# Row-broadcast DMA loads from DRAM scratch issued one source row at a time (normalisation factors, softmax weights, sample-step probabilities)

A Trainium2 kernel in Tile, reviewed for correctness before it was run.

## The reference

~~~python
import math
import jax
import jax.numpy as jnp
from jax import lax
import numpy as np
D_MODEL = 1024
BATCH = 1
SEQ = 1024
DEPTH = 1
DEC_BATCH = 8
DEC_SEQ = 1
PAST_LEN = 8192
PAGE_SIZE = 128
H_A = 8
HD_A = 64
D_A = H_A * HD_A
A_PATTERNS = ((128, 1), (512, 4), (2048, 16))
W_A = 2048
A_BLOCK = 128
H_B = 8
KV_B = 2
HD_B = 64
D_B = H_B * HD_B
W_B = 128
H_C = 4
HD_C = 128
D_C = H_C * HD_C
N_MEM = 256
NUM_BUCKETS = 32
MAX_DISTANCE = 2048
EPS = 1e-6
IN_SIZES = (D_A, D_A, D_A, D_A,
            D_B, KV_B * HD_B, KV_B * HD_B, D_B,
            D_C, D_C,
            D_MODEL, D_MODEL, D_MODEL)
IN_WIDTH = sum(IN_SIZES)
kernel_name = "hybrid_dilated_swa_memory_decoder_step"
def rms_norm(x, g):
    xf = x.astype(jnp.float32)
    y = xf * lax.rsqrt(jnp.mean(xf * xf, axis=-1, keepdims=True) + EPS)
    return (y * g.astype(jnp.float32)).astype(x.dtype)
def t5_bucket(dist):
    n = jnp.maximum(dist, 0)
    max_exact = NUM_BUCKETS // 2
    nf = jnp.maximum(n, 1).astype(jnp.float32)
    large = max_exact + (jnp.log(nf / max_exact) / math.log(MAX_DISTANCE / max_exact)
                         * (NUM_BUCKETS - max_exact)).astype(jnp.int32)
    return jnp.where(n < max_exact, n, jnp.minimum(large, NUM_BUCKETS - 1))
def heads(t, n, hd, g=None):
    t = t.reshape(t.shape[:-1] + (n, hd))
    return t if g is None else rms_norm(t, g)
def masked_softmax_stats(logits, mask):
    logits = jnp.where(mask, logits, -jnp.inf)
    m = jnp.max(logits, axis=-1, keepdims=True)
    p = jnp.exp(logits - m)
    s = jnp.sum(p, axis=-1, keepdims=True)
    return p / s, (m + jnp.log(s))[..., 0]
def sink_softmax(logits, mask, sink):
    logits = jnp.where(mask, logits, -jnp.inf)
    sink = sink.astype(jnp.float32)
    m = jnp.maximum(jnp.max(logits, axis=-1, keepdims=True), sink)
    p = jnp.exp(logits - m)
    return p / (jnp.sum(p, axis=-1, keepdims=True) + jnp.exp(sink - m))
def combine_by_denominator(outs, lses):
    wts = jax.nn.softmax(jnp.stack(lses, 0), axis=0)
    return jnp.einsum('gbsh,gbshe->bshe', wts, jnp.stack(outs, 0))
def dilated_attn_prompt(q, k, v, table_a):
    b, s, h, e = q.shape
    scale = HD_A ** -0.5
    outs, lses = [], []
    for w, d in A_PATTERNS:
        nb = w // d
        L = s // d
        c = math.gcd(L, A_BLOCK)
        nblk = L // c
        def strided(t):
            return t.reshape(b, L, d, h, e).transpose(0, 2, 1, 3, 4)
        qs = strided(q).reshape(b, d, nblk, c, h, e)
        pad = ((0, 0), (0, 0), (nb, 0), (0, 0), (0, 0))
        kp = jnp.pad(strided(k), pad)
        vp = jnp.pad(strided(v), pad)
        idx = jnp.arange(nblk)[:, None] * c + jnp.arange(c + nb)[None, :]
        kb = kp[:, :, idx]
        vb = vp[:, :, idx]
        logits = jnp.einsum('bdnqhe,bdnshe->bdnhqs', qs, kb,
                            preferred_element_type=jnp.float32) * scale
        rel = jnp.arange(c)[:, None] + nb - jnp.arange(c + nb)[None, :]
        bias = table_a[t5_bucket(rel * d)].astype(jnp.float32).transpose(2, 0, 1)
        mask = ((rel >= 0) & (rel <= nb))[None] & (idx >= nb)[:, None, :]
        p, lse = masked_softmax_stats(logits + bias, mask[None, None, :, None])
        o = jnp.einsum('bdnhqs,bdnshe->bdnqhe', p, vb.astype(jnp.float32))
        outs.append(o.reshape(b, d, L, h, e).transpose(0, 2, 1, 3, 4).reshape(b, s, h, e))
        lses.append(lse.transpose(0, 1, 2, 4, 3).reshape(b, d, L, h)
                    .transpose(0, 2, 1, 3).reshape(b, s, h))
    return combine_by_denominator(outs, lses)
def dilated_attn_sample(q, k_all, v_all, table_a):
    b, t, h, e = q.shape
    scale = HD_A ** -0.5
    wb = k_all.shape[1] - t
    qidx = wb + jnp.arange(t)
    outs, lses = [], []
    for w, d in A_PATTERNS:
        nb = w // d
        steps = jnp.arange(nb + 1)
        idx = qidx[:, None] - steps[None, :] * d
        safe = jnp.maximum(idx, 0)
        kg = k_all[:, safe]
        vg = v_all[:, safe]
        logits = jnp.einsum('bqhe,bqshe->bhqs', q, kg,
                            preferred_element_type=jnp.float32) * scale
        bias = table_a[t5_bucket(steps * d)].astype(jnp.float32).T[:, None, :]
        p, lse = masked_softmax_stats(logits + bias, (idx >= 0)[None, None])
        outs.append(jnp.einsum('bhqs,bqshe->bqhe', p, vg.astype(jnp.float32)))
        lses.append(lse.transpose(0, 2, 1))
    return combine_by_denominator(outs, lses)
def swa_sink_prompt(q, k, v, table_b, sinks):
    b, s, h, e = q.shape
    g = h // KV_B
    c = W_B
    nblk = s // c
    qb = q.reshape(b, nblk, c, KV_B, g, e)
    def band(t):
        tp = jnp.pad(t, ((0, 0), (c, 0), (0, 0), (0, 0))).reshape(b, nblk + 1, c, KV_B, e)
        return jnp.concatenate([tp[:, :-1], tp[:, 1:]], axis=2)
    kb, vb = band(k), band(v)
    logits = jnp.einsum('bnqhgd,bnshd->bnhgqs', qb, kb,
                        preferred_element_type=jnp.float32) * (HD_B ** -0.5)
    rel = jnp.arange(c)[:, None] + c - jnp.arange(2 * c)[None, :]
    bias = table_b[t5_bucket(rel)].astype(jnp.float32).transpose(2, 0, 1).reshape(KV_B, g, c, 2 * c)
    kpos_ok = (jnp.arange(nblk)[:, None] * c + jnp.arange(2 * c)[None, :]) >= c
    mask = ((rel >= 0) & (rel < W_B))[None] & kpos_ok[:, None, :]
    p = sink_softmax(logits + bias, mask[None, :, None, None], sinks.reshape(KV_B, g)[:, :, None, None])
    o = jnp.einsum('bnhgqs,bnshd->bnqhgd', p, vb.astype(jnp.float32))
    return o.reshape(b, s, h, e)
def swa_sink_sample(q, k_all, v_all, table_b, sinks):
    b, t, h, e = q.shape
    g = h // KV_B
    wb = k_all.shape[1] - t
    rel = (wb + jnp.arange(t))[:, None] - jnp.arange(wb + t)[None, :]
    mask = (rel >= 0) & (rel < W_B)
    qg = q.reshape(b, t, KV_B, g, e)
    logits = jnp.einsum('bqhgd,bshd->bhgqs', qg, k_all,
                        preferred_element_type=jnp.float32) * (HD_B ** -0.5)
    bias = table_b[t5_bucket(rel)].astype(jnp.float32).transpose(2, 0, 1).reshape(KV_B, g, t, wb + t)
    p = sink_softmax(logits + bias, mask, sinks.reshape(KV_B, g)[:, :, None, None])
    o = jnp.einsum('bhgqs,bshd->bqhgd', p, v_all.astype(jnp.float32))
    return o.reshape(b, t, h, e)
def mem_attn(q, mk, mv):
    logits = jnp.einsum('bqhd,bmhd->bhqm', q, mk,
                        preferred_element_type=jnp.float32) * (HD_C ** -0.5)
    p = jax.nn.softmax(logits, axis=-1)
    return jnp.einsum('bhqm,bmhd->bqhd', p, mv.astype(jnp.float32))
def mem_kv(mem, mem_ln_g, w_mem_kv, gk_c):
    mk, mv = jnp.split(rms_norm(mem, mem_ln_g) @ w_mem_kv, 2, axis=-1)
    return heads(mk, H_C, HD_C, gk_c), heads(mv, H_C, HD_C)
def layer_in(x, ln_g, w_in, gq_a, gk_a, gq_b, gk_b, gq_c):
    h = rms_norm(x, ln_g)
    pts = np.cumsum(IN_SIZES)[:-1].tolist()
    qa, ka, va, za, qb, kb, vb, zb, qc, zc, ga, gb, gc = jnp.split(h @ w_in, pts, axis=-1)
    qa = heads(qa, H_A, HD_A, gq_a)
    ka = heads(ka, H_A, HD_A, gk_a)
    va = heads(va, H_A, HD_A)
    qb = heads(qb, H_B, HD_B, gq_b)
    kb = heads(kb, KV_B, HD_B, gk_b)
    vb = heads(vb, KV_B, HD_B)
    qc = heads(qc, H_C, HD_C, gq_c)
    return qa, ka, va, za, qb, kb, vb, zb, qc, zc, ga, gb, gc
def layer_out(x, oa, ob, oc, za, zb, zc, ga, gb, gc, w_br_a, w_br_b, w_br_c, w_out):
    def branch(o, z, w):
        y = o.reshape(z.shape).astype(jnp.float32) * jax.nn.silu(z.astype(jnp.float32))
        return y.astype(x.dtype) @ w
    m = (jax.nn.sigmoid(ga) * branch(oa, za, w_br_a)
         + jax.nn.sigmoid(gb) * branch(ob, zb, w_br_b)
         + jax.nn.sigmoid(gc) * branch(oc, zc, w_br_c))
    return x + m @ w_out
def setup_inputs(seed: int = 0) -> dict:
    key = jax.random.key(seed)
    ks = jax.random.split(key, 32)
    f32 = jnp.float32
    def nrm(k, shape, scale=1.0):
        return jax.random.normal(k, shape, f32) * scale
    wa_buf = min(W_A, PAST_LEN)
    wb_buf = min(W_B, PAST_LEN)
    return {
        "x_prompt": nrm(ks[0], (BATCH, SEQ, D_MODEL)),
        "x_sample": nrm(ks[1], (DEC_BATCH, DEC_SEQ, D_MODEL)),
        "mem_prompt": nrm(ks[2], (BATCH, N_MEM, D_MODEL)),
        "cache_a_k": nrm(ks[3], (DEPTH, DEC_BATCH, wa_buf, H_A, HD_A)),
        "cache_a_v": nrm(ks[4], (DEPTH, DEC_BATCH, wa_buf, H_A, HD_A)),
        "cache_b_k": nrm(ks[5], (DEPTH, DEC_BATCH, wb_buf, KV_B, HD_B)),
        "cache_b_v": nrm(ks[6], (DEPTH, DEC_BATCH, wb_buf, KV_B, HD_B)),
        "cache_mem_k": nrm(ks[7], (DEPTH, DEC_BATCH, N_MEM, H_C, HD_C)),
        "cache_mem_v": nrm(ks[8], (DEPTH, DEC_BATCH, N_MEM, H_C, HD_C)),
        "rel_bias": nrm(ks[9], (NUM_BUCKETS, H_A + H_B), 0.5),
        "ln_g": 1.0 + nrm(ks[10], (DEPTH, D_MODEL), 0.05),
        "w_in": nrm(ks[11], (DEPTH, D_MODEL, IN_WIDTH), D_MODEL ** -0.5),
        "gq_a": 1.0 + nrm(ks[12], (DEPTH, HD_A), 0.05),
        "gk_a": 1.0 + nrm(ks[13], (DEPTH, HD_A), 0.05),
        "gq_b": 1.0 + nrm(ks[14], (DEPTH, HD_B), 0.05),
        "gk_b": 1.0 + nrm(ks[15], (DEPTH, HD_B), 0.05),
        "gq_c": 1.0 + nrm(ks[16], (DEPTH, HD_C), 0.05),
        "gk_c": 1.0 + nrm(ks[17], (DEPTH, HD_C), 0.05),
        "sinks_b": nrm(ks[18], (DEPTH, H_B), 0.5),
        "mem_ln_g": 1.0 + nrm(ks[19], (DEPTH, D_MODEL), 0.05),
        "w_mem_kv": nrm(ks[20], (DEPTH, D_MODEL, 2 * D_C), D_MODEL ** -0.5),
        "w_br_a": nrm(ks[21], (DEPTH, D_A, D_MODEL), D_A ** -0.5),
        "w_br_b": nrm(ks[22], (DEPTH, D_B, D_MODEL), D_B ** -0.5),
        "w_br_c": nrm(ks[23], (DEPTH, D_C, D_MODEL), D_C ** -0.5),
        "w_out": nrm(ks[24], (DEPTH, D_MODEL, D_MODEL), D_MODEL ** -0.5),
    }
def reference(x_prompt, x_sample, mem_prompt, cache_a_k, cache_a_v, cache_b_k, cache_b_v,
              cache_mem_k, cache_mem_v, rel_bias, ln_g, w_in, gq_a, gk_a, gq_b, gk_b, gq_c, gk_c,
              sinks_b, mem_ln_g, w_mem_kv, w_br_a, w_br_b, w_br_c, w_out):
    table_a = rel_bias[:, :H_A]
    table_b = rel_bias[:, H_A:]
    xp, xs = x_prompt, x_sample
    pa_k, pa_v, pb_k, pb_v, pm_k, pm_v = [], [], [], [], [], []
    sa_k, sa_v, sb_k, sb_v = [], [], [], []
    for l in range(DEPTH):
        qa, ka, va, za, qb, kb, vb, zb, qc, zc, ga, gb, gc = layer_in(
            xp, ln_g[l], w_in[l], gq_a[l], gk_a[l], gq_b[l], gk_b[l], gq_c[l])
        mk, mv = mem_kv(mem_prompt, mem_ln_g[l], w_mem_kv[l], gk_c[l])
        oa = dilated_attn_prompt(qa, ka, va, table_a)
        ob = swa_sink_prompt(qb, kb, vb, table_b, sinks_b[l])
        oc = mem_attn(qc, mk, mv)
        xp = layer_out(xp, oa, ob, oc, za, zb, zc, ga, gb, gc,
                       w_br_a[l], w_br_b[l], w_br_c[l], w_out[l])
        pa_k.append(ka[:, -W_A:])
        pa_v.append(va[:, -W_A:])
        pb_k.append(kb[:, -W_B:])
        pb_v.append(vb[:, -W_B:])
        pm_k.append(mk)
        pm_v.append(mv)
        qa, ka, va, za, qb, kb, vb, zb, qc, zc, ga, gb, gc = layer_in(
            xs, ln_g[l], w_in[l], gq_a[l], gk_a[l], gq_b[l], gk_b[l], gq_c[l])
        ka_all = jnp.concatenate([cache_a_k[l], ka], axis=1)
        va_all = jnp.concatenate([cache_a_v[l], va], axis=1)
        kb_all = jnp.concatenate([cache_b_k[l], kb], axis=1)
        vb_all = jnp.concatenate([cache_b_v[l], vb], axis=1)
        oa = dilated_attn_sample(qa, ka_all, va_all, table_a)
        ob = swa_sink_sample(qb, kb_all, vb_all, table_b, sinks_b[l])
        oc = mem_attn(qc, cache_mem_k[l], cache_mem_v[l])
        xs = layer_out(xs, oa, ob, oc, za, zb, zc, ga, gb, gc,
                       w_br_a[l], w_br_b[l], w_br_c[l], w_out[l])
        sa_k.append(ka)
        sa_v.append(va)
        sb_k.append(kb)
        sb_v.append(vb)
    return (xp, xs,
            jnp.stack(pa_k), jnp.stack(pa_v), jnp.stack(pb_k), jnp.stack(pb_v),
            jnp.stack(pm_k), jnp.stack(pm_v),
            jnp.stack(sa_k), jnp.stack(sa_v), jnp.stack(sb_k), jnp.stack(sb_v))
_drawn_inputs = setup_inputs
def setup_inputs(seed=0):
    import zlib
    import numpy as np
    out = dict(_drawn_inputs(seed))
    spreads = {}
    factors = {'gq_a': 8.0, 'gq_b': 8.0, 'gq_c': 8.0, 'sinks_b': 64.0}
    for name, (base, spread) in spreads.items():
        noise = np.random.default_rng([zlib.crc32(name.encode()), seed]).standard_normal(out[name].shape)
        drawn = base * np.exp(spread * noise) if base else spread * noise
        out[name] = jnp.asarray(drawn.astype(out[name].dtype))
    for name, factor in factors.items():
        out[name] = (out[name] * factor).astype(out[name].dtype)
    return out
~~~

## The kernel before

This version passed the check below.

Parts that the change does not touch are left out, as marked.

~~~python
import math
from collections import deque
import numpy as np
import concourse.bass as bass
import concourse.tile as tile
from concourse import mybir
from concourse.masks import make_identity
F32 = mybir.dt.float32
F32R = mybir.dt.float32r
AF = mybir.ActivationFunctionType
ALU = mybir.AluOpType
AX = mybir.AxisListType
PSUM = bass.MemoryType.PSUM
DRAM = bass.MemoryType.DRAM
P = 128
NS = 8
NP = 1024
NT = NP + NS
CH = NT // 3
NEG = -1.0e30
EPS = 1e-6
SC_C = 128 ** -0.5
PARTS = ((0, 0), (0, 1), (1, 0))
EARLY = 3
AHEAD_FIRST, AHEAD = 3, 2
SPLIT_FIRST, SPLIT = 3, 2
BUSY, BUSY_SAMPLES = 3000.0, 3500.0
POOL_LATE_W, POOL_LATE_H = 750.0, -500.0
NORM = (8, 4, 4)
WARM = 6
SLABS = 47
OH_COLS = 3 * 384 + 385 + 129
def ap(t, off, dims):
    return bass.AP(tensor=t.tensor, offset=t.offset + off, ap=dims)
def free(a):
# ... lines 36 to 43 left out
class Pace:
# ... lines 45 to 78 left out
    def note(self, eng, op, outs, ins, fn, accum):
        rd = self.ready
        t0 = max([self.t[eng]] + [rd.get(a.tensor.name, 0.0) for a in ins])
        if op == "dma_start":
            self.t[eng] = t0 + 50
            hw = self.t["hw"] = max(self.t["hw"], t0) + 450
            b = 4.0 * outs[0].ap[0][1] * free(outs[0])
            d = self.t["dma"] = max(self.t["dma"], hw + 650) + b / 360.0
            end = d + 1000
# ... lines 88 to 115 left out
class Kern:
    def __init__(self, tc, io):
# ... lines 118 to 124 left out
        self.flags = set()
        self.banks = {}
        self.groups = 0
        self.rb = {}
        self.begun = False
        self.start = True
# ... lines 131 to 133 left out
    def slab(self, dt=F32, nm="s"):
        return self.slabs.tile([P, NT], dt, name=self.name(nm), tag="S", bufs=SLABS)
    def small(self, shape, tag, bufs, dt=F32):
        return self.smalls.tile(shape, dt, name=self.name(tag), tag=tag, bufs=bufs)
    def ps(self, tag, bufs):
        t = self.psums.tile([P, 512], F32, name=self.name("ps" + tag), tag=tag, bufs=bufs)
        self.banks.setdefault(tag, deque([None] * bufs)).append(t.tensor.name)
        self.banks[tag].popleft()
        return t
    def bank(self, tag="T", n=1):
        b = self.banks.get(tag)
        return b is None or all(self.pace.used.get(x, 0.0) <= self.pace.t["tensor"] for x in list(b)[:n])
    def psT(self):
        return self.ps("T", 2)
    def dram(self, shape, dt=F32, nm="d"):
        return self.drams.tile(shape, dt, name=self.name(nm))
    def ok(self, *tiles):
        now = self.pace.t["tensor"]
        return all(self.pace.ready.get(t.tensor.name, 0.0) <= now for t in tiles)
    def when(self, tiles, f, *a, banks=0, soon=False):
        self.waiting.append((self.tick_no, tiles, f, a, banks, soon))
    def after(self, flag, f, *a):
        if flag in self.flags:
            f(*a)
        else:
            self.when([], self.after, flag, f, *a, soon=True)
    def idle(self, busy=BUSY):
        t = self.pace.t
        return self.duos is None or not self.begun or max(t["vector"], t["scalar"]) <= t["tensor"] + busy
    def tick(self):
# ... lines 164 to 170 left out
        for w in todo:
            t, tiles, f, a, banks, soon = w
            if t < self.tick_no and (soon or self.idle()) and self.ok(*tiles) and self.bank("T", banks):
                f(*a)
            else:
                self.waiting.append(w)
        if self.idle():
            self.wpump()
    def need(self, flag):
        n = 0
        while flag not in self.flags:
            self.pace.t["tensor"] += 100.0
            self.tick()
            n += 1
            assert n < 30000, flag
    def round(self, out, in_):
        t = self.pace.t
        if t["gpsimd"] <= t["scalar"]:
            self.nc.gpsimd.tensor_scalar(out, in_, 1.0, 0.0, op0=ALU.mult, op1=ALU.add)
        else:
            self.nc.scalar.activation(out, in_, AF.Copy)
    def rest(self, out, in_, lead, bias=0.0):
        t = self.pace.t
        pool = self.wi > 5 and t["gpsimd"] + 1.1 * free(in_) + bias < t["vector"]
        (self.nc.gpsimd if pool else self.nc.vector).tensor_sub(out, in_, lead.bitcast(F32))
    def wfetch(self, i):
        src, w = self.W[i]
        t = self.slab(F32, "wr")
        self.nc.sync.dma_start(out=t[:, :w], in_=src)
        self.wraw[i] = t
    def wlead(self, i):
        w = self.W[i][1]
        hi = self.slab(F32R, "wh")
        self.round(hi[:, :w], self.wraw[i][:, :w])
        self.wsp[i] = (hi, None)
    def wrest(self, i):
        w = self.W[i][1]
        hi, lo = self.wsp[i][0], self.slab(F32R, "wl")
        self.rest(lo[:, :w], self.wraw.pop(i)[:, :w], hi[:, :w], POOL_LATE_W if self.start else 0.0)
        self.wsp[i] = (hi, lo)
    def wget(self):
        i = self.wi
        self.wahead(i + 1, i + 1, i + 1)
        self.wi += 1
        return self.wsp.pop(i)
    def wahead(self, dma, lead, rest):
        for i in range(self.wd, min(dma, len(self.W))):
            self.wfetch(i)
            self.wd = i + 1
        for i in range(self.wh, min(lead, len(self.W))):
# ... lines 221 to 266 left out
    def bias_tables(self):
        nc, io = self.nc, self.io
        rb = self.small([32, 16], "rb", 1)
        nc.sync.dma_start(out=rb, in_=io["rel_bias"])
        self.tab = self.dram([8, OH_COLS], nm="tab")
        self.rep = {}
        cols = [0, 384, 768, 1152, 1537, OH_COLS]
        def load(s):
# ... lines 275 to 277 left out
            nc.sync.dma_start(out=oh[:8, 512:512 + w], in_=io["addc"][:, c:c + w])
            self.when([oh, rb], table, s, oh)
        def table(s, oh):
            c, w = cols[s], cols[s + 1] - cols[s]
            ad = oh[:8, 512:512 + w]
            p = self.psT()
            h0 = 8 if s in (2, 4) else 0
            nc.tensor.matmul(p[:8, :w], rb[:, h0:h0 + 8], oh[:32, :w], start=True, stop=True)
            nc.vector.tensor_tensor(ad, p[:8, :w], ad, op=ALU.add)
            if s < 3:
# ... lines 288 to 294 left out
        load(0)
    def bias_tile(self, dst, s, h):
        for g in range(4):
            self.nc.sync.dma_start(out=dst[32 * g:32 * g + 32], in_=ap(self.rep[s], h * 32 * 384 + 127 - 32 * g, [[383, 32], [1, 256]]))
    def mem_load(self, j, half):
        if half == 0:
# ... lines 301 to 313 left out
    def w_first(self):
        src, w = self.W[0]
        raw, hi, lo = self.slab(F32, "wr"), self.slab(F32R, "wh"), self.slab(F32R, "wl")
        self.wsp[0] = (hi, lo)
        self.wd = self.wh = self.wr = 1
        def load(half):
            s = slice(half * 512, half * 512 + 512)
            self.nc.sync.dma_start(out=raw[:, s], in_=src[:, s])
        def split(half):
            s = slice(half * 512, half * 512 + 512)
# ... lines 324 to 326 left out
    def mem_squares(self):
# ... lines 328 to 335 left out
        nc.gpsimd.tensor_add(a[:, :256], a[:, :256], a[:, 256:512])
        self.when([a], self.rstd, a, 0, 2, P, 0, "mrb", soon=True)
    def rstd(self, acc, c0, n, m, scratch, flag):
        nc = self.nc
# ... lines 340 to 347 left out
        nc.vector.tensor_tensor(d[:m].rearrange("p (j t) -> p j t", j=n), self.ident[:m, None, :m].to_broadcast([m, n, m]),
                                r[:m, :n, None].to_broadcast([m, n, m]), op=ALU.mult)
        self.when([acc], self.rstd_row, d, n, m, r, flag, soon=True)
    def rstd_row(self, d, n, m, r, flag):
        p = self.psT()
        self.nc.tensor.matmul(p[:, :n * m], self.ones[:m], d[:m], start=True, stop=True)
        self.rb[flag] = (p, r)
        self.flags.add(flag)
    def mem_phase(self):
# ... lines 357 to 366 left out
        def squares():
# ... lines 368 to 370 left out
            nc.gpsimd.tensor_mul(sq[:, :1024], kraw[:, :1024], kraw[:, :1024])
            self.when([sq, sh], left, sq, sh, sl, soon=True)
        def left(sq, sh, sl):
            self.rest(sl[:, :1024], sq[:, :1024], sh[:, :1024])
            self.when([sl, sh], sums, sh, sl, soon=True)
        def sums(sh, sl):
            pk = self.psT()
# ... lines 378 to 384 left out
            nc.vector.reciprocal(rs[:4, :256], rs[:4, :256])
            self.when([rs], rows, rs, soon=True)
        def rows(rs):
            sc = self.dram([4, 256])
            nc.sync.dma_start(out=sc, in_=rs[:4, :256])
            self.when([sc], bc, sc, soon=True)
        def bc(sc):
            rbk = self.slab(F32, "rbk")
            nc.sync.dma_start(out=rbk[:, :1024], in_=ap(sc, 0, [[0, P], [1, 1024]]))
            self.when([rbk], fin, rbk, soon=True)
        def fin(rbk):
            nc.vector.scalar_tensor_tensor(kraw[:, :1024], kraw[:, :1024], self.vec[:, 21:22], rbk[:, :1024], op0=ALU.mult, op1=ALU.mult)
# ... lines 397 to 401 left out
        self.need("mrb")
        row, rb = self.rb.pop("mrb")
        nc.vector.tensor_tensor(k3, k3, row[:, None, :256].to_broadcast([P, 4, 256]), op=ALU.mult)
        row = None
        self.after(("h", 2), self.when, [kraw], squares)
        self.mvh, self.mvl = self.slab(F32R, "mvh"), self.slab(F32R, "mvl")
        mv32 = self.slab(F32, "mv")
        ds = [self.ps("O", 2) for _ in range(2)]
        for kk in range(4):
            w = self.wget()
            for tb in range(2):
                s = slice(tb * P, (tb + 1) * P)
                for j, (y, z, x) in enumerate(self.order(2)):
                    nc.tensor.matmul(ds[tb][:, :512], rhs[2 * kk + x][z][:, s], w[y][:, x * 512:(x + 1) * 512],
                                     start=kk == 0 and j == 0, stop=kk == 3 and j == 5)
                yield
        for tb in range(2):
            o = slice(tb * 512, (tb + 1) * 512)
            nc.scalar.activation(mv32[:, o], ds[tb], AF.Copy, scale=rb[:, tb:tb + 1])
            nc.scalar.activation(self.mvh[:, o], mv32[:, o], AF.Copy)
            nc.vector.tensor_sub(self.mvl[:, o], mv32[:, o], self.mvh[:, o].bitcast(F32))
            nc.sync.dma_start(out=io["o_mv"][tb], in_=mv32[:, o])
        ds = rb = None
        self.mhl = None
    def x_part(self, c, i):
        t = self.slab(F32, "x")
        n = min(3, 8 - 3 * i)
        self.nc.sync.dma_start(out=t[:, :n * CH].rearrange("p (k t) -> p k t", k=n),
                               in_=ap(self.io["xT"], 3 * i * P * NT + c * CH, [[NT, P], [P * NT, n], [1, CH]]))
        return t
    def x_load(self, c):
        x = [self.x_part(c, i) for i in range(3)]
        self.after(("xrb", c - 1), self.when, x, self.x_squares, c, x)
    def x_squares(self, c, x, q=()):
        q = list(q)
        for i in range(len(q), 3):
# ... lines 438 to 441 left out
            if c and i < 2:
                self.when([t], self.x_squares, c, x, q, soon=True)
                return
        if c:
            self.when(q, self.x_sum, c, x, q, soon=True)
        else:
            self.x_sum(c, x, q)
    def x_sum(self, c, x, q):
# ... lines 450 to 454 left out
        nc.vector.tensor_add(a[:, :CH], a[:, :CH], a[:, 2 * CH:])
        self.when([a], self.rstd, a, 0, 4, 86, CH, ("xrb", c), soon=True)
        self.when([a], self.x_norm, c, x, 0, soon=True)
        if c < 2:
            self.x_load(c + 1)
    def x_norm(self, c, x, k0):
        nc = self.nc
        if ("xrb", c) not in self.flags or k0 == 0 and not self.ok(self.rb["xrb", c][0]):
            self.when([], self.x_norm, c, x, k0, soon=True)
            return
        rb = self.rb["xrb", c][0][:, :CH]
        if not self.h:
            self.h = [(self.slab(F32R, "hh"), self.slab(F32R, "hl")) for _ in range(8)]
# ... lines 468 to 470 left out
        for i in range(len(ts) + 1):
            if i < len(ts):
                k, t = ts[i]
                nc.vector.scalar_tensor_tensor(t, t, self.vec[:, k:k + 1], rb, op0=ALU.mult, op1=ALU.mult)
                nc.scalar.activation(self.h[k][0][:, s], t, AF.Copy)
            if i:
                k, t = ts[i - 1]
                self.rest(self.h[k][1][:, s], t, self.h[k][0][:, s], POOL_LATE_H)
        if k1 < 8:
            self.when([], self.x_norm, c, x, k1, soon=True)
            return
        self.rb.pop(("xrb", c))
        self.flags.add(("h", c))
        if c == 2:
            self.when([], self.bias_tables, soon=True)
    def normed(self, gains, hd, done, chunk_major=False):
        nc = self.nc
        nt = len(gains)
        per = P // hd
        nr = per * nt
        ss = None
        raws = []
        def sums(ti, c, sh, sl, ss):
            for x, t in enumerate((sh, sl)):
                o = (126 if per == 2 else 254) - (32 * c + per * ti)
                nc.tensor.matmul(ss[:, :CH], self.sel[:, o:o + P], t,
                                 start=ti == 0 and c == 0 and x == 0, stop=ti == nt - 1 and c == 2 and x == 1)
            if ti == nt - 1 and c == 2:
                self.when([ss], stats, ss, soon=True)
        def stats(ss):
            rs = self.small([P, CH], "st", 1)
            n = 64 + nr
            nc.scalar.activation(rs[:n], ss[:n, :CH], AF.Sqrt, bias=self.eps[:n], scale=1.0 / hd)
            nc.vector.reciprocal(rs[:n], rs[:n])
            self.flags.add(("stats", self.groups))
            self.when([rs], rows, rs, soon=True)
        def rows(rs):
            sc = self.dram([nr, NT])
            for c in range(3):
                nc.sync.dma_start(out=sc[:, c * CH:(c + 1) * CH], in_=rs[32 * c:32 * c + nr])
            self.when([sc], bc, sc, 0, soon=True)
        def bc(sc, ti):
            rb = self.slab(F32, "rb")
            nc.sync.dma_start(out=rb, in_=ap(sc, per * ti * NT, [[NT, per], [0, hd], [1, NT]]))
            self.when([rb], fin, rb, sc, ti)
        def fin(rb, sc, ti):
            if ti + 1 < nt:
                self.when([], bc, sc, ti + 1, soon=True)
            nc.vector.scalar_tensor_tensor(raws[ti], raws[ti], gains[ti], rb, op0=ALU.mult, op1=ALU.mult)
            done(ti, raws[ti])
        def unit(ti, c, w):
            nonlocal ss
            raw = raws[ti]
            d = self.ps("D", 2)
            yield from self.fm(d, w, self.h, 8, c * CH, (c + 1) * CH)
            s = slice(c * CH, (c + 1) * CH)
            t = self.slab(F32R, "sq")
            sh, sl = t[:, :CH], t[:, CH:2 * CH]
            t = None
            sq = self.small([P, CH], "c1", 2)
            nc.scalar.activation(sh, d[:, :CH], AF.Square)
            nc.scalar.activation(raw[:, s], d[:, :CH], AF.Copy)
            nc.gpsimd.tensor_mul(sq, raw[:, s], raw[:, s])
            nc.gpsimd.tensor_sub(sl, sq, sh.bitcast(F32))
            if ss is None:
                if self.groups:
                    self.need(("stats", self.groups))
                self.groups += 1
                ss = self.ps("M", 1)
            self.when([sh, sl], sums, ti, c, sh, sl, ss, soon=True)
            yield
        if chunk_major:
            ws = []
            for c in range(3):
                self.need(("h", c))
                for ti in range(nt):
                    if c == 0:
                        ws.append(self.wget())
                        raws.append(self.slab(F32, "raw"))
                    yield from unit(ti, c, ws[ti])
        else:
            for ti in range(nt):
                w = self.wget()
                raws.append(self.slab(F32, "raw"))
                for c in range(3):
                    yield from unit(ti, c, w)
    def z_tile(self, mixer, t):
        nc = self.nc
        w = self.wget()
        sz = self.slab(F32, "sz")
        for c in range(3):
# ... lines 562 to 566 left out
            yield
        nc.gpsimd.tensor_copy(self.zs[:, mixer * 4 + t, :], sz[:, NP:NT])
        nc.sync.dma_start(out=self.zsc[mixer, t], in_=sz[:, :NP])
    def va_phase(self):
        nc, io = self.nc, self.io
# ... lines 572 to 577 left out
        for half in range(2):
            cs = slice(half * 256, (half + 1) * 256)
            ws = [self.wget() for _ in range(2)]
            for tb in range(9):
# ... lines 582 to 599 left out
                else:
                    self.when([v], turn, half, v, banks=1)
                yield
            ws = None
# ... lines 604 to 682 left out
        class Head:
            lead = 1
            def __init__(self, h):
                self.h = h
            def ready(self):
                return ("qc", self.h) in K.flags and "mk" in K.flags
            def prep(self):
                q = K.qc.pop(self.h)
                self.q = K.slab(F32R, "qh"), K.slab(F32R, "ql")
                nc.scalar.activation(self.q[0][:, :NP], q[:, :NP], AF.Copy)
                nc.vector.tensor_sub(self.q[1][:, :NP], q[:, :NP], self.q[0][:, :NP].bitcast(F32))
            def duos(self):
                st = K.small([P, 2, 8], "stc", 2)
                o = K.slab(F32, "oc")
                for d in range(4):
                    yield DuoC(K, self.h, d, self.q, st, o)
            def done(self):
                self.q = None
        return [Head(h) for h in range(4)]
    def chain_c(self, h, st, o):
        nc = self.nc
        w = self.small([P, 8], "wc", 2)
        nc.vector.reciprocal(w, st[:, 1])
        nc.vector.tensor_scalar(w, w, 0.25, None, op0=ALU.mult)
        self.when([w], self.row_chain, w, 8, 2, h, [o], [[0, P], [1, NP]], banks=1)
    def row_chain(self, w, n, mixer, t, os, dims):
        nc = self.nc
        p = self.psT()
        nc.tensor.transpose(p[:n, :P], w, self.ident)
        r = self.small([32, P], "wr", 1)
        nc.scalar.activation(r[:n], p[:n, :P], AF.Copy)
        sc = self.dram([n, P])
        nc.sync.dma_start(out=sc, in_=r[:n])
        self.when([sc], self.row_bc, sc, mixer, t, os, dims, soon=True)
    def row_bc(self, sc, mixer, t, os, dims):
        nc = self.nc
        ws = []
        for i in range(len(os)):
            wt = self.slab(F32, "wt")
            nc.sync.dma_start(out=wt[:, :NP], in_=ap(sc, 2048 * i, dims))
            ws.append(wt)
        self.when(ws, self.row_fin, ws, mixer, t, os)
    def row_fin(self, ws, mixer, t, os):
        nc = self.nc
        o, w = os[0], ws[0]
        if mixer:
            nc.vector.tensor_mul(o[:, :NP], o[:, :NP], w[:, :NP])
            self.row_out(mixer, t, o)
        else:
            nc.gpsimd.tensor_mul(os[1][:, :NP], os[1][:, :NP], ws[1][:, :NP])
            nc.vector.tensor_mul(_nat(o), _nat(o), _res(w))
            self.when(os, self.row_add, t, os)
    def row_add(self, t, os):
        self.nc.vector.tensor_add(_nat(os[0]), _nat(os[0]), _res(os[1]))
        self.row_out(0, t, os[0])
    def row_out(self, mixer, t, o):
        self.nc.sync.dma_start(out=self.ysc[mixer, t], in_=o[:, :NP])
        self.flags.add(("y", mixer, t))
    def heads_b(self):
        K = self
        class Head:
            lead = 0
            def __init__(self, h):
                self.h = h
# ... lines 747 to 767 left out
                t, hh = divmod(self.h, 2)
                if hh == 0:
                    K.stb, K.ob = K.small([P, 8, 2, 2], "stb", 2), K.slab(F32, "ob")
                for d in range(4):
                    yield DuoN(K, self.q2, K.kbs[t // 2], self.bias, d, K.stb[:, 2 * d:2 * d + 2, hh], hh, K.vbs[t // 2], K.ob, K.nsink[:, self.h:self.h + 1],
                               (lambda t=t, st=K.stb, o=K.ob: K.when([st], K.chain_b, t, st, o)) if hh == 1 and d == 3 else None)
            def done(self):
                self.q2 = self.bias = None
                if self.h == 3:
                    K.kbs[0] = None
                if self.h == 7:
                    K.kbs = K.vbs = None
        return [Head(h) for h in range(8)]
    def chain_b(self, t, st, o):
        nc = self.nc
        e = self.small([P, 2, 8], "eb", 2)
        for hh in range(2):
            h = 2 * t + hh
            nc.scalar.activation(e[:, hh], st[:, :, hh, 0], AF.Exp, bias=self.vec[:, 24 + h:25 + h], scale=1.0)
        w = self.small([P, 2, 8], "wb", 2)
        for hh in range(2):
            nc.vector.tensor_add(e[:, hh], e[:, hh], st[:, :, hh, 1])
        nc.vector.reciprocal(w, e)
        nc.vector.tensor_scalar(w, w, 0.25, None, op0=ALU.mult)
        self.when([w], self.row_chain, w.rearrange("p h b -> p (h b)"), 16, 1, t, [o], [[NP, 2], [0, 64], [1, NP]], banks=1)
    def heads_a(self):
        K = self
        class Head:
            lead = 3
            def __init__(self, h):
                self.h = h
            def ready(self):
                return ("qa", self.h // 2) in K.flags and "va" in K.flags
            def prep(self):
                t, hh = divmod(self.h, 2)
                self.q2 = K.split_q(K.qa[t], hh)
                self.k2 = K.split_k(K.ka[t], hh)
                if hh:
                    K.qa[t] = K.ka[t] = None
                self.v = [K.v_load(self.h, s) for s in range(2)]
                if hh == 0:
                    K.bias_a = K.slab(F32, "bias")
                    for j in range(4):
                        K.bias_tile(K.bias_a[:, 256 * j:256 * j + 256], j % 2, self.h + j // 2)
                self.bias = [K.bias_a[:, 256 * j:256 * j + 256] for j in (2 * hh, 2 * hh + 1)]
                if self.h == 7:
                    K.bias_a = None
            def duos(self):
                t, hh = divmod(self.h, 2)
# ... lines 817 to 829 left out
    def v_load(self, h, s):
# ... lines 831 to 833 left out
        if s == 0:
            nc.sync.dma_start(out=vf.rearrange("p (b c) -> p b c", b=8), in_=ap(self.vsc, h * P, [[1024, P], [P * 1024, 8], [1, P]]))
        else:
            v4 = vf.rearrange("p (r b c) -> p r b c", r=4, b=2)
            for b in range(2):
                nc.sync.dma_start(out=v4[:, :, b], in_=ap(self.vsc, b * 512 * 1024 + h * P, [[4 * 1024, P], [1024, 4], [1, P]]))
        return v
    def chain_a(self, t, st, o):
        nc = self.nc
        sc = self.dram([P, 32])
        nc.sync.dma_start(out=sc, in_=st[0].rearrange("p j b h q -> p (j b h q)"))
        self.when([sc], self.chain_a2, t, st, o, sc, soon=True)
    def chain_a2(self, t, st, o, sc):
        nc = self.nc
        rn = self.small([P, 16, 2], "rn", 2)
        r4 = rn.rearrange("p (r x) q -> p r (x q)", r=4)
        for jj in range(4):
            nc.sync.dma_start(out=r4[32 * jj:32 * jj + 32], in_=ap(sc, jj * 8, [[128, 32], [32, 4], [1, 8]]))
        self.when([rn], self.chain_a3, t, st, o, rn)
    def chain_a3(self, t, st, o, rn):
        nc = self.nc
        rr = st[1].rearrange("p r b h q -> p (r b h) q")
        m = self.small([P, 16], "am", 2)
        e = self.small([P, 2, 16], "ae", 2)
        d = self.small([P, 2, 16], "ad", 2)
        nc.vector.tensor_tensor(m, rn[:, :, 0], rr[:, :, 0], op=ALU.min)
        nc.vector.tensor_sub(e[:, 0], m, rn[:, :, 0])
        nc.vector.tensor_sub(e[:, 1], m, rr[:, :, 0])
        nc.scalar.activation(e, e, AF.Exp)
        nc.vector.tensor_mul(d[:, 0], e[:, 0], rn[:, :, 1])
        nc.vector.tensor_mul(d[:, 1], e[:, 1], rr[:, :, 1])
        nc.vector.tensor_add(m, d[:, 0], d[:, 1])
        nc.vector.reciprocal(m, m)
        w = self.small([P, 2, 2, 4, 2], "aw", 2)
        m4 = m.rearrange("p (r b h) -> p r b h", r=4, b=2)
        for s in range(2):
            for hh in range(2):
                nc.vector.scalar_tensor_tensor(w[:, s, hh], e[:, s].rearrange("p (r b h) -> p r b h", r=4, b=2)[:, :, :, hh], 0.25,
                                               m4[:, :, :, hh], op0=ALU.mult, op1=ALU.mult)
        self.when([w], self.row_chain, w.rearrange("p s h r b -> p (s h r b)"), 32, 0, t, o, [[NP, 2], [0, 64], [1, NP]], banks=1)
    def sample(self, mixer, t, nh, q, k, v, ksrc, vsrc, tabcol, sink):
        nc = self.nc
        npat = len(ksrc)
        nk = npat * P
        nx = NS * nh
        n = nk + 1 if k is not None else nk
        kt = self.slab(F32, "ck")
        nc.sync.dma_start(out=kt[:, :NP], in_=ksrc[0])
        yield q,
        while not self.bank():
            yield ()
        p = self.psT()
        nc.tensor.transpose(p[:NS, :P], q, self.ident)
        qt = self.small([NS, P], "sqt", 1)
        nc.scalar.activation(qt, p[:NS, :P], AF.Copy)
        if k is not None:
            qk = self.small([P, NS, 2], "sqk", 1)
            nc.gpsimd.memset(qk, 0.0)
            for hh in range(2):
                s = slice(64 * hh, 64 * hh + 64)
                nc.gpsimd.tensor_mul(qk[s, :, hh], q[s], k[s])
        yield qt,
        dq = self.dram([NS, P])
        nc.sync.dma_start(out=dq, in_=qt)
        L = self.small([2 * NS, 385], "sL", 1)
        if tabcol is not None:
            nc.sync.dma_start(out=L[:, :n], in_=ap(self.tab, 2 * t * OH_COLS + tabcol, [[0, NS], [OH_COLS, 2], [1, n]]))
        yield dq,
        qb = self.slab(F32, "qbc")
        nc.sync.dma_start(out=qb[:, :NP], in_=ap(dq, 0, [[0, P], [1, NP]]))
        lg = self.small([P, 3, nx], "lg", 2)
        for i in range(npat):
# ... lines 906 to 921 left out
        if k is not None:
            nc.tensor.matmul(pt[:nx, nk:n], qk.rearrange("p b h -> p (b h)"), self.ones[:, 0:1], start=True, stop=True,
                             skip_group_check=True)
        sc = 1.0 if tabcol is not None else SC_C
        st = self.small([2 * NS, 4], "sst", 2)[:nx]
        if tabcol is not None:
# ... lines 928 to 931 left out
        if sink is not None:
            nc.vector.tensor_tensor(st[:, 0:1], st[:, 0:1], sink, op=ALU.max)
        nc.vector.tensor_scalar(st[:, 1:2], st[:, 0:1], -sc, None, op0=ALU.mult)
        yield st, L
        nc.scalar.activation(L[:nx, :n], L[:nx, :n], AF.Exp, bias=st[:, 1:2], scale=sc, accum_out=st[:, 2:3])
        if sink is not None:
            nc.scalar.activation(st[:, 3:4], sink, AF.Exp, bias=st[:, 1:2], scale=1.0)
        yield st, L
        if sink is not None:
            nc.vector.tensor_add(st[:, 2:3], st[:, 2:3], st[:, 3:4])
        nc.vector.reciprocal(st[:, 2:3], st[:, 2:3])
        nc.vector.tensor_scalar(L[:nx, :n], L[:nx, :n], st[:, 2:3], 0.25, op0=ALU.mult, op1=ALU.mult)
        yield L,
        dp = [self.dram([nh, NS, P]) for _ in range(npat)]
        for i in range(npat):
            nc.sync.dma_start(out=ap(dp[i], 0, [[P, NS], [NS * P, nh], [1, P]]), in_=L[:nx, i * P:(i + 1) * P])
        ds = dp[0]
        if k is not None:
            ds = self.dram([2, NS])
            nc.sync.dma_start(out=ap(ds, 0, [[1, NS], [NS, 2], [1, 1]]), in_=L[:nx, nk:n])
        yield tuple(dp) + (ds,)
        og = self.small([P, 4, NS], "sog", 2)
        if k is not None:
            pself = self.small([P, NS], "spsf", 2)
            nc.sync.dma_start(out=pself, in_=ap(ds, 0, [[NS, 2], [0, 64], [1, NS]]))
        for i in range(npat):
            pb = self.slab(F32, "pb")
            nc.sync.dma_start(out=pb[:, :NP], in_=ap(dp[i], 0, [[NP, nh], [0, P // nh], [1, NP]]))
            yield pb, vt
            nc.gpsimd.tensor_mul(vt[:, :NP], vt[:, :NP], pb[:, :NP])
            yield vt,
            nc.vector.tensor_reduce(og[:, i], vt[:, :NP].rearrange("p (b k) -> p b k", b=NS), AX.X, ALU.add)
            if i:
                nc.vector.tensor_add(og[:, 0], og[:, 0], og[:, i])
            if i + 1 < npat:
                vt = self.slab(F32, "cv")
                nc.sync.dma_start(out=vt[:, :NP], in_=vsrc[i + 1])
        if k is not None:
            nc.vector.tensor_mul(og[:, 3], pself, v)
            nc.vector.tensor_add(og[:, 0], og[:, 0], og[:, 3])
        nc.vector.tensor_copy(self.ys[:, mixer * 4 + t], og[:, 0])
        self.flags.add(("ys", mixer, t))
    def samples(self):
        io = self.io
        for t in range(4):
            while ("qc", t) not in self.flags:
                yield ()
            yield from self.sample(2, t, 1, self.qs[:, 8 + t], None, None, [io["cmk"][t, i] for i in range(2)],
                                   [io["cmv"][t, i] for i in range(2)], None, None)
        for t in range(4):
            while ("qb", t) not in self.flags or "vb" not in self.flags or "va" not in self.flags:
                yield ()
            if t % 2 == 0:
                kv = t // 2
                a, b = slice(64 * kv, 64 * kv + 64), slice(64 - 64 * kv, 128 - 64 * kv)
                kd = self.small([P, 2, NS], "skd", 2)
                for i, src in enumerate((self.ks_b, self.vs_b)):
                    self.nc.vector.tensor_copy(kd[a, i], src[a])
                    self.nc.vector.tensor_copy(kd[b, i], src[a])
                yield kd,
            yield from self.sample(1, t, 2, self.qs[:, 4 + t], kd[:, 0], kd[:, 1], [io["cbk"][t // 2]], [io["cbv"][t // 2]],
# ... lines 993 to 998 left out
    def vb_tile(self):
# ... lines 1000 to 1007 left out
        nc.sync.dma_start(out=io["o_vb"], in_=v)
        nc.gpsimd.tensor_copy(self.vs_b, v[:, NP:NT])
        self.vb = v
        self.flags.add("vb")
    def vb_turn(self):
# ... lines 1013 to 1023 left out
        self.vb = None
    def y_fetch(self, mixer):
        nc = self.nc
        for t in range(4):
            self.need(("y", mixer, t))
            self.need(("ys", mixer, t))
        self.y = [None] * 4
        def load(t):
            r, z = self.slab(F32, "yr"), self.slab(F32, "zr")
            nc.sync.dma_start(out=r[:, :NP], in_=self.ysc[mixer, t])
            nc.sync.dma_start(out=z[:, :NP], in_=self.zsc[mixer, t])
            nc.gpsimd.tensor_mul(r[:, NP:NT], self.ys[:, mixer * 4 + t], self.zs[:, mixer * 4 + t])
            self.when([r, z], mul, t, r, z)
        def mul(t, r, z):
# ... lines 1038 to 1041 left out
        def split(t, r):
# ... lines 1043 to 1046 left out
            if None not in self.y:
                self.flags.add(("yhl", mixer))
        load(0)
        load(1)
# ... lines 1051 to 1060 left out
    def m_split(self, mt, c):
# ... lines 1062 to 1068 left out
        if c == 2:
            self.m[mt] = None
    def gates(self, mixer):
        return [True] * (8 - EARLY) + [False] * 8 if mixer == 2 else [True, True] + [False, True] * 6 + [False] * 2
    def branch(self, mixer, first, last):
        nc = self.nc
        mt, n = 0, EARLY if first else 0
        if not first:
            self.y_fetch(mixer)
        for g in self.gates(mixer):
            if g:
                yield from self.gate()
                n += 1
                if first and n == 5:
                    self.y_fetch(mixer)
                if last and n == 8:
                    self.h = None
                continue
            if mt == 0:
                self.need(("yhl", mixer))
            w = self.wget()
            sg = self.sg.pop(0)
# ... lines 1091 to 1130 left out
    def weights(self):
        io = self.io
        W = []
# ... lines 1134 to 1247 left out
    def run(self):
        tc = self.tc
        with tc.tile_pool(name="slabs", bufs=1) as self.slabs, tc.tile_pool(name="smalls", bufs=1) as self.smalls, \
                tc.tile_pool(name="psums", bufs=1, space=PSUM) as self.psums, \
                tc.tile_pool(name="drams", bufs=1, space=DRAM) as self.drams, tc.manual_schedule():
# ... lines 1253 to 1277 left out
class Duo:
    carry = False
    prev = None
    def at(self, b, half):
        c = 256 * b + 128 * half
        return self.L[:, c:c + P]
    def turn(self, src, slot):
        self.K.nc.tensor.transpose(self.pt[:, slot * P:(slot + 1) * P], src, self.K.ident)
    def t_prev(self):
# ... lines 1287 to 1319 left out
    def close(self, p):
        K = self.K
# ... lines 1322 to 1346 left out
class DuoN(Duo):
# ... lines 1348 to 1370 left out
    def soft(self):
        nc = self.K.nc
        L = self.L = self.K.small([P, 512], "L", 2)
# ... lines 1374 to 1429 left out
class DuoC(Duo):
# ... lines 1431 to 1443 left out
    def soft(self):
        K, nc = self.K, self.K.nc
        L = self.L = K.small([P, 512], "L", 2)
# ... lines 1447 to 1470 left out
    def fin(self):
        K = self.K
# ... lines 1473 to 1521 left out
def _layout(i):
# ... lines 1523 to 1535 left out
    a["vec"] = np.ascontiguousarray(np.concatenate(
        [g["ln_g"][0].reshape(8, P).T, g["mem_ln_g"][0].reshape(8, P).T, two(g["gq_a"][0]), two(g["gk_a"][0]), two(g["gq_b"][0]),
         two(g["gk_b"][0]), g["gq_c"][0][:, None], g["gk_c"][0][:, None], np.zeros((P, 2), np.float32),
         np.broadcast_to(g["sinks_b"][0], (P, 8)), np.tile(g["sinks_b"][0].reshape(4, 2).T, (64, 1))], 1))
# ... lines 1540 to 1555 left out
_OUTS = {"o_y": (8, P, NT), "o_ka": (4, P, NT), "o_va": (NT, 512), "o_kb": (P, NT), "o_vb": (P, NT), "o_mk": (P, 1024), "o_mv": (2, P, 512)}
def kernel(**inputs):
# ... lines 1558 to 1562 left out
    for n, v in arrays.items():
        io[n] = nc.dram_tensor(n, v.shape, mybir.dt.from_np(v.dtype), kind="ExternalInput").ap()
    for n, s in _OUTS.items():
        io[n] = nc.dram_tensor(n, s, F32, kind="ExternalOutput").ap()
# ... lines 1567 to 1582 left out
~~~

## The change

Several places write a few rows to a DRAM scratch tile and read them back replicated over groups of partitions. Where there are two rows, the three-level source pattern has 2 as its outermost dimension, which limits how many DMA engines the transfer can use. A helper `spread` now issues one DMA per source row, each replicating that row over `P // rows` partitions, so the outermost dimension on both sides is 64 or 128. The row-chain functions pass a row count instead of a literal access pattern.

~~~diff
--- before.py
+++ after.py
@@ -192,8 +192,12 @@
     def rest(self, out, in_, lead, bias=0.0):
         t = self.pace.t
         pool = self.wi > 5 and t["gpsimd"] + 1.1 * free(in_) + bias < t["vector"]
         (self.nc.gpsimd if pool else self.nc.vector).tensor_sub(out, in_, lead.bitcast(F32))
+    def spread(self, dst, src, off, n, rows):
+        m = P // rows
+        for r in range(rows):
+            self.nc.sync.dma_start(out=dst[r * m:(r + 1) * m], in_=ap(src, off + r * n, [[0, m], [1, n]]))
     def wfetch(self, i):
         src, w = self.W[i]
         t = self.slab(F32, "wr")
         self.nc.sync.dma_start(out=t[:, :w], in_=src)
@@ -510,9 +514,9 @@
                 nc.sync.dma_start(out=sc[:, c * CH:(c + 1) * CH], in_=rs[32 * c:32 * c + nr])
             self.when([sc], bc, sc, 0, soon=True)
         def bc(sc, ti):
             rb = self.slab(F32, "rb")
-            nc.sync.dma_start(out=rb, in_=ap(sc, per * ti * NT, [[NT, per], [0, hd], [1, NT]]))
+            self.spread(rb, sc, per * ti * NT, NT, per)
             self.when([rb], fin, rb, sc, ti)
         def fin(rb, sc, ti):
             if ti + 1 < nt:
                 self.when([], bc, sc, ti + 1, soon=True)
@@ -703,24 +707,24 @@
         nc = self.nc
         w = self.small([P, 8], "wc", 2)
         nc.vector.reciprocal(w, st[:, 1])
         nc.vector.tensor_scalar(w, w, 0.25, None, op0=ALU.mult)
-        self.when([w], self.row_chain, w, 8, 2, h, [o], [[0, P], [1, NP]], banks=1)
-    def row_chain(self, w, n, mixer, t, os, dims):
+        self.when([w], self.row_chain, w, 8, 2, h, [o], 1, banks=1)
+    def row_chain(self, w, n, mixer, t, os, rows):
         nc = self.nc
         p = self.psT()
         nc.tensor.transpose(p[:n, :P], w, self.ident)
         r = self.small([32, P], "wr", 1)
         nc.scalar.activation(r[:n], p[:n, :P], AF.Copy)
         sc = self.dram([n, P])
         nc.sync.dma_start(out=sc, in_=r[:n])
-        self.when([sc], self.row_bc, sc, mixer, t, os, dims, soon=True)
-    def row_bc(self, sc, mixer, t, os, dims):
+        self.when([sc], self.row_bc, sc, mixer, t, os, rows, soon=True)
+    def row_bc(self, sc, mixer, t, os, rows):
         nc = self.nc
         ws = []
         for i in range(len(os)):
             wt = self.slab(F32, "wt")
-            nc.sync.dma_start(out=wt[:, :NP], in_=ap(sc, 2048 * i, dims))
+            self.spread(wt[:, :NP], sc, 2048 * i, NP, rows)
             ws.append(wt)
         self.when(ws, self.row_fin, ws, mixer, t, os)
     def row_fin(self, ws, mixer, t, os):
         nc = self.nc
@@ -788,9 +792,9 @@
         for hh in range(2):
             nc.vector.tensor_add(e[:, hh], e[:, hh], st[:, :, hh, 1])
         nc.vector.reciprocal(w, e)
         nc.vector.tensor_scalar(w, w, 0.25, None, op0=ALU.mult)
-        self.when([w], self.row_chain, w.rearrange("p h b -> p (h b)"), 16, 1, t, [o], [[NP, 2], [0, 64], [1, NP]], banks=1)
+        self.when([w], self.row_chain, w.rearrange("p h b -> p (h b)"), 16, 1, t, [o], 2, banks=1)
     def heads_a(self):
         K = self
         class Head:
             lead = 3
@@ -869,9 +873,9 @@
         for s in range(2):
             for hh in range(2):
                 nc.vector.scalar_tensor_tensor(w[:, s, hh], e[:, s].rearrange("p (r b h) -> p r b h", r=4, b=2)[:, :, :, hh], 0.25,
                                                m4[:, :, :, hh], op0=ALU.mult, op1=ALU.mult)
-        self.when([w], self.row_chain, w.rearrange("p s h r b -> p (s h r b)"), 32, 0, t, o, [[NP, 2], [0, 64], [1, NP]], banks=1)
+        self.when([w], self.row_chain, w.rearrange("p s h r b -> p (s h r b)"), 32, 0, t, o, 2, banks=1)
     def sample(self, mixer, t, nh, q, k, v, ksrc, vsrc, tabcol, sink):
         nc = self.nc
         npat = len(ksrc)
         nk = npat * P
@@ -952,12 +956,12 @@
         yield tuple(dp) + (ds,)
         og = self.small([P, 4, NS], "sog", 2)
         if k is not None:
             pself = self.small([P, NS], "spsf", 2)
-            nc.sync.dma_start(out=pself, in_=ap(ds, 0, [[NS, 2], [0, 64], [1, NS]]))
+            self.spread(pself, ds, 0, NS, 2)
         for i in range(npat):
             pb = self.slab(F32, "pb")
-            nc.sync.dma_start(out=pb[:, :NP], in_=ap(dp[i], 0, [[NP, nh], [0, P // nh], [1, NP]]))
+            self.spread(pb[:, :NP], dp[i], 0, NP, nh)
             yield pb, vt
             nc.gpsimd.tensor_mul(vt[:, :NP], vt[:, :NP], pb[:, :NP])
             yield vt,
             nc.vector.tensor_reduce(og[:, i], vt[:, :NP].rearrange("p (b k) -> p b k", b=NS), AX.X, ALU.add)
~~~

## The check

The check is the build for the chip, then a run in the instruction-level simulator with its race detector on. The run must end, and the outputs must be finite and agree with the reference within bounds. The ways it can end:

A. it passes
B. a data race: two accesses to the same memory (SBUF, PSUM or DRAM) that nothing orders, a PSUM bank conflict among them
C. a semaphore race: a wait that different increments can meet, or an increment or clear that is not ordered with a wait and can change what the wait sees
D. deadlock or hang: instructions wait on each other for ever, whether the build finds the cycle, the simulator stops, or the run times out
E. NaN or inf turns up in an output or on the way
F. wrong values: finite, but they differ from the reference by more than the check allows
G. a read of memory that was never written or still holds another tile's data, or an access out of bounds
H. the build refuses the kernel: no space, an operand or instruction that the hardware rules do not allow, or a check of the builder such as low-precision accumulation
I. the chip stops the program with an error

## The review, before the run

**What moves.** `spread` writes `dst[r * m:(r + 1) * m]` from `ap(src, off + r * n, [[0, m], [1, n]])` with `m = P // rows`. Each call site must match its old pattern in address and coverage.

**Call sites, with numbers.**
- `normed.bc`: the old pattern was `[[NT, per], [0, hd], [1, NT]]` at `per * ti * NT`. With hd 64, per is 2 and m is 64, so the rows are `2*ti` and `2*ti+1`. With hd 128, per is 1 and m is 128. Both match, and all 1032 columns are written.
- `row_bc`, mixer 2: `sc` is `[8, P]`, which is 1024 elements. One row goes to 128 partitions. Match.
- `row_bc`, mixer 1: `sc` is `[16, P]`. The rows are 0..1023 and 1024..2047, each on 64 partitions. Match.
- `row_bc`, mixer 0: `sc` is `[32, P]`, with `i` in 0 and 1 at offset `2048 * i`. The last element read is 2048 + 1024 + 1023 = 4095, the last of 4096. In bounds.
- `pself`: `ds` is `[2, NS]`, n is 8 and m is 64. Match.
- `pb`: row `r` of `[nh, NS, P]` starts at `r * NP`, and m is `P // nh`. Match for nh 1 and 2.

All 128 partitions of every destination are written over the columns later read, so no unwritten SBUF reaches `fin`, `row_fin` or the sample multiply.

**Signatures.** `chain_c`, `chain_b` and `chain_a3` now pass 1, 2 and 2. `row_chain` forwards `rows` to `row_bc` through `self.when`. No visible caller still passes a list.

**Operand legality.** A leading zero step over DRAM is already used by `ap(sc, 0, [[0, P], [1, 1024]])` and by the `qb` load. Partition slices of a tile or view as DMA destinations already appear in `bias_tile`. Both sides now have shape `[m, n]`. The last dimension is contiguous and each engine gets few descriptors.

**Ordering.** The two DMAs write disjoint partitions of one tile. Tile makes the consumer wait for both, as it already does for the four DMAs of `bias_tile`. The DRAM reads touch parts of a scratch tile whose writes cover them. For `ds`, the write `[[1, NS], [NS, 2], [1, 1]]` covers 0..15 and the reads are 0..7 and 8..15, so the read-after-write dependency exists for each. Each DRAM scratch call makes a freshly named tile, so the visible code shows no reuse there. No semaphore is hand-written.

**Slot reuse.** Both halves go out on `nc.sync` in order. The first takes the slab slot and the second follows in the same stream.

**Numerics.** The bytes delivered are the same. A shifted pace may move a `rest` or `round` to another engine, but the operation stays the same.

**Least trusted place: the emission order.** `Pace.note` charges each DMA 50 on the issuing engine and 450 on `hw`. Roughly 13 loads in `normed`, 12 in `row_bc` and 24 in `sample` become two, about 49 extra DMAs and 22 µs of modelled issue time over the kernel. `ok` and `idle` read those clocks, so `when` callbacks fire at other ticks and the emitted order changes.

Slabs are nearly exhausted: 47 × 4128 B is 194,016 B per partition, out of about 208 KiB usable (the Trainium skill, "SBUF — State Buffer"). If a slab lives long enough that a sync DMA waits for a slot whose last reader needs a later sync DMA, the build finds a deadlock.

Against that, no new slab is allocated. By its own split, each broadcast tile becomes ready at most about half a microsecond later in the model. Work advances through `need`, `when` and the ticks, and the 30,000-step limit is far off. PSUM use per callback is unchanged, with the `banks=1` guards kept. The omitted lines prevent a full slot count, so some risk stays.

**Motive.** The Trainium skill, "DMA: Bandwidth & Descriptors", says an outermost dimension below 16 confines a DMA to that many engines. The split is consistent with that.

A 0.83, B 0.02, C 0.01, D 0.09, E 0.01, F 0.01, G 0.01, H 0.02, I 0.00
Forecast: A

## The result

The version passed the check. It also gave the right result on a Trainium2 chip.

## Which parts matter

Each of these was run through the same check:

- the change without its part at lines 514 to 514 (from `nc.sync.dma_start(out=rb, in_=ap(sc, per * ti * NT, [[NT, per], [0, hd`) of the kernel before: passed the check

## Why

The change replaces single replicating loads with one load per source row. It holds because every pair of loads covers the same partitions with the same bytes as before, and nothing downstream reads a tile before both loads are in.

**Addresses.** `spread` reads `ap(src, off + r * n, [[0, m], [1, n]])` into `dst[r * m:(r + 1) * m]`, with `m = P // rows`. The old `[[NT, per], [0, hd], [1, NT]]` put row `per * ti + r` on partitions `r * hd` to `r * hd + hd - 1`. Since `per = P // hd`, `m` equals `hd`, so the two agree. For mixer 0, `2048 * i` with `n = NP` and two rows ends at element 4095 of the `[32, P]` scratch tile. Passing `NP` in place of `NT` in `bc` would have started the second row inside the first, with a source of 1024 columns against a destination of 1032. That slip is not run.

**Coverage.** With `rows` 1 or 2, `m` is 128 or 64, and the loop fills all 128 partitions. With two rows, a loop that stopped one row early would leave partitions 64 to 127 unwritten, and the simulator fills unwritten memory with NaN. That slip is not run.

**Ordering at the consumer.** In `fin`, `scalar_tensor_tensor(raws[ti], raws[ti], gains[ti], rb, ...)` reads all of `rb`. The framework tracks both writes to the tile and generates the waits. The passed kernel already relied on this in `bias_tile`, where four `dma_start` calls fill slices of one destination. `self.when([rb], fin, rb, sc, ti)` decides only when the instruction is emitted and is not a synchronisation.

**Ordering at the scratch tile.** `normed.rows` fills `sc` with three column pieces, `sc[:, c * CH:(c + 1) * CH]`. Each row load crosses all three, so it must wait for all three. The mixed layout of `ds`, written with `[[1, NS], [NS, 2], [1, 1]]`, covers elements 0 to 15, and the two `pself` loads read 0 to 7 and 8 to 15.

**Signature change.** `chain_c`, `chain_b` and `chain_a3` pass 1, 2 and 2, and `row_chain` hands `rows` on to `row_bc`. A caller still passing a list would stop the build at `P // rows`. That slip is not run.

**Emission order.** `Pace.note` adds 450 to the `hw` clock for each load, so callbacks that test `ok` or `idle` can be emitted at a different point. No slab is added, and a broadcast tile still takes one slot at its first write. The build and the simulator run both ended, so this order has no cycle over slots.

**What the runs decide.** The kernel before passed, the full change passed, and the change with the old load restored in `normed.bc` passed. The result therefore does not depend on which form the normalisation load takes, and the `row_bc`, `pself` and `pb` parts stand without it.

**What they do not settle.** No run isolates those other parts from one another. The runs give no timing, so whether the split is faster is open. How many of the 47 slabs were free at the worst point is not shown either.

## On a chip

A simulator pass alone leaves open how the real DMA engines finish the two loads relative to each other, and what the split does to the time. On the first, the stated result says that the version also gave the right result on a Trainium2 chip; it does not show in which order the loads finished. Nothing shown gives a timing on the chip.

## The review in hindsight

The forecast of A was right. The step that decided it was working each call site with numbers, for example "The last element read is 2048 + 1024 + 1023 = 4095, the last of 4096. In bounds." Together with the coverage check, this closed wrong values and unwritten reads from the printed lines alone.

The review put its largest remaining doubt, 0.09, on a deadlock from a shifted emission order. The code gave the reason to keep that low: no slab call is added, and each broadcast tile still has one first write. The lines left out prevent a full slot count, and the review said so.

One small looseness: "about 49 extra DMAs and 22 µs of modelled issue time" is the `hw` clock at 450 per load. The issuing engine's own clock moves by only 50 per load, about 2.5 µs in all. The count of 24 for `sample` also rests on three patterns for mixer 0, which the printed lines suggest without stating. Neither affects the verdict.

## What to carry to other kernels

When one multi-level broadcast load is split into several, write out for each call site the source offset, row length and partition range, and check that the pieces fill all partitions over the columns later read and stay inside the source. Check every caller when a parameter changes its meaning, such as a pattern becoming a row count. In a kernel whose emission order follows a timing model, also ask whether more loads add tiles or only delay existing ones. The Trainium skill, "DMA: Bandwidth & Descriptors", gives the motive: the slowest non-size-1 dimension on both sides sets the number of DMA engines, so an outermost 2 allows at most two.
